# A change to a kernel

A Trainium2 kernel in Tile. Each change is traced through the code before it is run; then its result is given, and at the end why.

## The inputs

From the reference program:

~~~python
D_MODEL = 1024
BATCH = 1
SEQ = 512
DEPTH = 1
D_MIX = D_MODEL
N_MIXERS = 4
GROUP_W = D_MIX // N_MIXERS
HEAD_DIM = 64
N_HEADS_G = GROUP_W // HEAD_DIM
SSD_STATE = 128
SSD_CONV = 4
SSD_CHUNK = 128
RWKV_DECAY_LORA = 32
RWKV_A_LORA = 32
RWKV_GATE_LORA = 64
RWKV_GN_EPS = 64e-5
GLA_DK = GROUP_W // 2
GLA_HEAD_K = GLA_DK // N_HEADS_G
GLA_GATE_LORA = 16
GLA_GATE_TAU = 16.0
GLA_CHUNK = 64
MLSTM_CONV = 4
MLSTM_CHUNK = 64
N_EXPERTS = 32
TOP_K = 4
D_EXPERT = D_MODEL
SWIGLU_LIMIT = 7.0
SWIGLU_ALPHA = 1.702
EXPERT_BLOCK = 128
PLE_DIM = 256
DEEPNORM_ALPHA = (2 * DEPTH) ** 0.25
DEEPNORM_BETA = (8 * DEPTH) ** -0.25
LN_EPS = 1e-5
NORM_EPS = 1e-5
SSD_SPLITS = (GROUP_W, GROUP_W, SSD_STATE, SSD_STATE, N_HEADS_G)
RWKV_SPLITS = (GROUP_W, GROUP_W, GROUP_W, RWKV_DECAY_LORA, RWKV_A_LORA, RWKV_GATE_LORA)
GLA_SPLITS = (GLA_DK, GLA_DK, GROUP_W, GLA_GATE_LORA, GROUP_W)
MLSTM_SPLITS = (GROUP_W, GROUP_W, GROUP_W, N_HEADS_G, N_HEADS_G, GROUP_W)
~~~

The reference program's inputs, by name, type and shape:

~~~text
x: float32 [1, 512, 1024]
p: float32 [1, 1, 512, 256]
w_in: float32 [1, 1024, 3484]
w_out: float32 [1, 1024, 1024]
ln1_g: float32 [1, 1024]
ln1_b: float32 [1, 1024]
ssd_conv_w: float32 [1, 4, 512]
ssd_conv_b: float32 [1, 512]
ssd_a_log: float32 [1, 4]
ssd_dt_bias: float32 [1, 4]
ssd_d: float32 [1, 4]
ssd_norm_g: float32 [1, 256]
rwkv_mu: float32 [1, 896]
rwkv_w0: float32 [1, 256]
rwkv_w_up: float32 [1, 32, 256]
rwkv_a0: float32 [1, 256]
rwkv_a_up: float32 [1, 32, 256]
rwkv_g_up: float32 [1, 64, 256]
rwkv_k_k: float32 [1, 256]
rwkv_k_a: float32 [1, 256]
rwkv_r_k: float32 [1, 4, 64]
rwkv_ln_g: float32 [1, 256]
rwkv_ln_b: float32 [1, 256]
gla_gate_up: float32 [1, 16, 128]
gla_gate_b: float32 [1, 128]
gla_norm_g: float32 [1, 256]
mlstm_conv_w: float32 [1, 4, 512]
mlstm_conv_b: float32 [1, 512]
mlstm_i_b: float32 [1, 4]
mlstm_f_b: float32 [1, 4]
mlstm_norm_g: float32 [1, 256]
router_w: float32 [1, 1024, 32]
router_b: float32 [1, 32]
exp_w_gu: float32 [1, 32, 1024, 2048]
exp_b_gu: float32 [1, 32, 2048]
exp_w_down: float32 [1, 32, 1024, 1024]
exp_b_down: float32 [1, 32, 1024]
ple_gate_w: float32 [1, 1024, 1024]
ple_proj: float32 [1, 256, 1024]
ln2_g: float32 [1, 1024]
ln2_b: float32 [1, 1024]
~~~

## The kernel

This version passes the check below. Parts that the changes do not touch are left out, as marked.

~~~python
import math
from contextlib import ExitStack
import concourse.bass as bass
import concourse.tile as tile
from concourse import mybir
from concourse._compat import with_exitstack
F32 = mybir.dt.float32
F32R = mybir.dt.float32r
BF = mybir.dt.bfloat16
I32 = mybir.dt.int32
U32 = mybir.dt.uint32
AF = mybir.ActivationFunctionType
ALU = mybir.AluOpType
PSUM = bass.MemoryType.PSUM
# ... lines 15 to 17 left out
D = 1024
E = 32
NT = 4
KT = 8
C0 = math.exp(-0.5)
SLOTS = {"rb": 14, "xh": 8, "wr": 2, "wh": 2, "wl": 2, "zb": 4, "zc": 7, "yy": 2, "rc": 4, "rd": 6, "mc": 5, "md": 4}
BANKS = {"r": 2, "o": 1, "p": 2, "m": 3}
RING2 = 8
RING3, XG, AB = 8, 2, 2
NS = 3
BIG = 18
TURN = [0, 1] + sorted(range(2, 32), key=lambda r: (r - 1.5) / (BIG - 2) if r < BIG else (r - BIG + 0.7) / (32 - BIG))
GROUPS_OF = [NS if r < BIG else NS - 1 for r in range(32)]
OPT = {"conv": ("sx0",), "lnt": ("vv","va","aa","va"), "lov": ("zb",), "pl": (0,5,8,13,16,21), "pt": (), "em": 20, "wk": 6, "ml": 0, "hold": 0, "gm": (0,), "pe": 0, "order": "SABZDIgvLqmoM", "wm": (10,8,0), "bn": (), "ad": (), "rb": (2,0,3), "pf": {(0,1):15}, "ex": 4, "xq": 1, "aq": 1,  "ap": 2, "t1": (8,8), "pa": 1,  "op": ((2,1),(0,))}
# ... lines 32 to 34 left out
BI = {n: i for i, n in enumerate(BLOCKS)}
GROUPS = ["sz", "go", "mv", "gv", "mo"]
GI = {n: i for i, n in enumerate(GROUPS)}
PV = {}
def _pv(name, n):
    PV[name] = (sum(w for _, w in PV.values()), n)
# ... lines 41 to 43 left out
NPV = sum(w for _, w in PV.values())
@with_exitstack
def tile_hybrid_trunk(ctx: ExitStack, tc: tile.TileContext, A, out, dbg=None):
    nc = tc.nc
    v, s, g, pe, sy = nc.vector, nc.scalar, nc.gpsimd, nc.tensor, nc.sync
    const = ctx.enter_context(tc.tile_pool(name="const", bufs=1))
    dram = ctx.enter_context(tc.tile_pool(name="dram", bufs=1, space=DRAM))
# ... lines 51 to 59 left out
    x1d = dram.tile([T, D], F32, name="x1d")
    accd = dram.tile([T, D], F32, name="accd")
    ovt = dram.tile([128, E + 2], F32, name="ovt")
    ove = dram.tile([128, 1], I32, name="ove")
    R = {
# ... lines 65 to 67 left out
        "biasd": dram.tile([96, 3 * D], BF, name="biasd"),
        "sel": const.tile([96, E], BF, name="sel"),
        "iota": const.tile([128, 128], BF, name="iota"), "iotas": {NS: const.tile([128, 4, 32 * NS], BF, name="iotas")},
        "row": const.tile([128, 1], F32, name="row"), "own": const.tile([96, 1], F32, name="own"),
        "e32": const.tile([128, E], F32, name="e32"), "onb": const.tile([128, 128], BF, name="onb"), "trib": const.tile([128, 128], BF, name="trib"), "auxi": const.tile([128, NT, 2], BF, name="auxi"), "mx": const.tile([128, NT, 8], F32, name="mx"), "oh": const.tile([128, NT, 4, E], BF, name="oh"),
    }
    rbp = ctx.enter_context(tc.tile_pool(name="rbp", bufs=1, side="right"))
    with ExitStack() as mix:
        mixers(tc, nc, A, rbp, dram, mix, ctx, ident, ones, tri, x1d, accd, R, dbg)
    if dbg is not None and "acc" not in dbg:
        return
    moe(ctx, tc, nc, A, ident, rbp, R, x1d, accd, ovt, ove, out, dbg)
def _rsqrt(nc, pool, y, x, scale, eps, name):
# ... lines 81 to 83 left out
    if y.shape[-1] == 1:
# ... lines 85 to 87 left out
        for _ in range(3):
# ... lines 89 to 94 left out
    for _ in range(3):
# ... lines 96 to 98 left out
def mixers(tc, nc, A, rbp, dram, mix, ctx, ident, ones, tri, x1d, accd, R, dbg):
    v, s, g, pe, sy = nc.vector, nc.scalar, nc.gpsimd, nc.tensor, nc.sync
    mp = mix.enter_context(tc.tile_pool(name="mp", bufs=1))
    wk = mix.enter_context(tc.tile_pool(name="wk", bufs=1))
    wq = mix.enter_context(tc.tile_pool(name="wq", bufs=1))
    early = ExitStack()
    wrp = ctx.enter_context(tc.tile_pool(name="wrp", bufs=1, side="right"))
    wz = early.enter_context(tc.tile_pool(name="wz", bufs=1, side="right"))
    pg = mix.enter_context(tc.tile_pool(name="pg", bufs=1, space=PSUM))
    def tl(tag, shape, name, dtype=F32):
        return {"rb": rbp, "zb": wz, "zc": wz, "rd": wz, "wr": wrp, "yy": wq, "rc": wq, "mc": wq}.get(tag, wk).tile(shape, dtype, name=name, tag=tag, bufs=SLOTS[tag])
    def ps(tag, name):
        return pg.tile([128, 512], F32, name=name, tag=tag, bufs=BANKS[tag])
    def mm(o, l, r, start=True, stop=True, **kw):
        pe.matmul(o, l, r, start=start, stop=stop, **kw)
    def flat(t):
        return t.rearrange("p a b -> p (a b)")
    W2 = [128, 2, 512]
    def split(src, shape, name, hi="wh", lo="wl", raw="wr"):
        w = tl(raw, shape, name)
# ... lines 119 to 125 stand in the diff
    def warm(n):
        p = ps("m", "warm")
        for _ in range(n):
            mm(p, wt[:, 0:128], wt)
    wt = mp.tile([128, 512], BF, name="wt")
    v.memset(wt, 0.0)
    warm(OPT["wm"][0])
    w0 = wsplit(0)
    x2 = [split(A["xT"][:, 2 * h:2 * h + 2], W2, f"x{h}", "xh", "xh", "zb") for h in range(4)]
    xh, xl = [x[0] for x in x2], [x[1] for x in x2]
    pv = mp.tile([128, NPV], F32, name="pv")
    tv = mp.tile([128, 16], F32, name="tv")
    up = mp.tile([128, 256], F32, name="up")
    gup = mp.tile([128, 128], F32, name="gup")
    gv = mp.tile([128, 4, 256], F32, name="gv")
    for t_, n in ((pv, "pv"), (tv, "tv"), (up, "up")):
        nc.scalar.dma_start(t_, A[n])
    nc.scalar.dma_start(gup[96:112], A["gup"])
    nc.scalar.dma_start(flat(gv), A["gv"].to_broadcast([128, 1024]))
# ... lines 145 to 160 left out
    ris = tl("zb", W2, "ris")
# ... lines 162 to 165 left out
    for q in range(2):
        r = slice(64 * q, 64 * q + 64)
# ... lines 168 to 178 left out
    def proj(name):
        i = BI[name]
        wh, wl = w0 if i == 0 else wsplit(i)
        p = ps("p", "pj")
        n = 0
        for a, b in ((wh, xh), (wl, xh), (wh, xl)):
            for k in range(KT):
                if i == 0 and n in (2, 4, 6):
                    warm(OPT["wm"][1])
# ... lines 188 to 190 left out
    def projt(name):
        i = GI[name]
        w = [split(A["wT"][i, h], [128, 4, 256], "w") for h in range(2)]
        for c in range(NT):
            tk = slice(128 * c, 128 * c + 128)
            p = ps("p", "pt")
            n = 0
            for a, b in ((0, xh), (1, xh), (0, xl)):
                for k in range(KT):
                    mm(p[:, 0:256], b[k // 2][:, k % 2, tk], w[k // 4][a][:, k % 4], start=(n == 0), stop=(n == 3 * KT - 1))
# ... lines 201 to 203 left out
    def finish_tm(name, k, i, y, tag, pt="m"):
# ... lines 205 to 207 left out
        tk = slice(128 * i, 128 * i + 128)
        p = ps(pt, "yT")
# ... lines 210 to 212 left out
        s.activation(yh[:, :, tk], pp_, AF.Copy)
        R["done"] = v.tensor_sub(yl[:, :, tk], pp_, yh[:, :, tk].bitcast(F32)).ins
        if dbg is not None and name in dbg:
            sy.dma_start(dbg[name][128 * i:128 * i + 128], y)
    def rsqrt(y, x, scale, eps, name):
        _rsqrt(nc, mp, y, x, scale, eps, name)
    def shift_mix(p, i, dst):
        s.activation(dst, p, AF.Copy, scale=omu[:, i:i + 1])
        v.scalar_tensor_tensor(dst[:, 1:], p[:, :511], P("mu", i), dst[:, 1:], op0=ALU.mult, op1=ALU.add)
    HP = [(j, p, slice(64 * p, 64 * p + 64)) for j in range(2) for p in range(2)]
    def rwkv():
        lo = tl("rc", [128, 512], "lo")
# ... lines 225 to 250 left out
        ep, em, eex = tl("rb", W2, "ep"), tl("rb", W2, "em"), sgw
        s.activation(ep, cs, AF.Exp, scale=-C0 / 2)
        s.activation(em, cs, AF.Exp, scale=C0 / 2)
# ... lines 254 to 313 left out
        g.iota(iu, pattern=[[-1, 16], [1, 32]], base=0, channel_multiplier=0)
# ... lines 315 to 323 left out
        for t_, src in zip(td, (Tx, Tn)):
# ... lines 325 to 349 left out
        def turned(c):
            tk = slice(64 * c, 64 * c + 64)
            KT_, VU = tl("rd", [128, 256], "KT"), tl("rd", [128, 4, 64], "VU")
            p_ = ps("o", "kT")
            for j in range(2):
                pe.transpose(p_[:, 128 * j:128 * j + 128], KB[j][:, c].rearrange("p a b -> p (a b)"), ident)
                pe.transpose(p_[0:64, 256 + 128 * j:384 + 128 * j], rv_[:, j, tk], ident)
            s.activation(KT_, p_[:, 0:256], AF.Copy)
            s.activation(VU[0:64].rearrange("p a b -> p (a b)"), p_[0:64, 256:512], AF.Copy)
            return KT_, VU
        ahead = turned(0)
        for c in range(8):
# ... lines 362 to 367 left out
            pw = ps("r", "WO")
# ... lines 369 to 378 left out
            pu = ps("r", "U")
# ... lines 380 to 495 left out
    def wide(src, name, tag="mc"):
# ... lines 497 to 512 left out
    def ssd():
# ... lines 514 to 530 left out
        for c in range(NT):
            tk = slice(128 * c, 128 * c + 128)
# ... lines 533 to 580 left out
    def mlstm():
        mq, mk, vm = Z["mq"], Z["mk"], Z["mv"]
        csp, Gr, one, nm = (tl("rc", [128, 512], n) for n in ("csp", "Gr", "one", "nm"))
# ... lines 584 to 586 left out
        v.tensor_tensor_scan(nm, one, Gr, 0.0, op0=ALU.mult, op1=ALU.max)
# ... lines 588 to 592 left out
        for i in reversed(range(NT)):
# ... lines 594 to 634 left out
            v.tensor_reduce(rd[:, 2], h64_(y), axis=mybir.AxisListType.X, op=ALU.add)
# ... lines 636 to 638 left out
            v.tensor_reduce(rd[:, 3], h64_(sq), axis=mybir.AxisListType.X, op=ALU.add)
            rsqrt(rd[:, 4], rd[:, 3], 1.0 / 64, 1e-5, f"mr{i}")
            v.tensor_tensor(h64_(y), h64_(y), b64(rd[:, 4]), op=ALU.mult)
            (v if i in OPT["gm"] else g).tensor_mul(y, y, gv[:, 3])
            finish_tm("y_mlstm", 6, i, y, "rb", "o")
    def gla():
        vg = Z["gv"]
        la, ge, eq = Z["la"], Z["ge"], Z["eq"]
        qb = [tl("zb", [128, 2, 512], f"qb{i}") for i in range(2)]
# ... lines 648 to 650 left out
        for h in range(4):
            r = slice(32 * h, 32 * h + 32)
# ... lines 653 to 662 left out
        s.activation(flat(kdt), p, AF.Copy)
# ... lines 664 to 666 left out
        for c in range(7):
            i, cp = c // 2, c % 2
            r = slice(64 * cp, 64 * cp + 64)
# ... lines 670 to 676 left out
        for c in range(NT):
            tk = slice(128 * c, 128 * c + 128)
            p = ps("m", "ga")
            for i in range(2):
                mm(p[:, 256 * i:256 * i + 256], ki[:, tk], qb[i][:, :, tk])
            at = tl("mc", [128, 4, 128], "at")
            v.tensor_tensor(at, p.rearrange("p (h t) -> p h t", h=4), mbd[:, None].to_broadcast([128, 4, 128]),
                            op=ALU.mult)
            po = ps("m", "go")
            for h in range(4):
                mm(po[:, 64 * h:64 * h + 64], at[:, h], vg[:, c, 64 * h:64 * h + 64], start=(h == 0), stop=(h == 3),
                   skip_group_check=True)
            for cp in range(2):
                if c == 0 and cp == 0:
                    continue
                t64 = slice(128 * c + 64 * cp, 128 * c + 64 * cp + 64)
# ... lines 693 to 700 left out
            v.tensor_reduce(gr[:, 0], h64_(sq), axis=mybir.AxisListType.X, op=ALU.add)
# ... lines 702 to 705 left out
    def biases():
        it = tl("md", [128, 128], "it", I32)
        g.iota(it, pattern=[[1, 128]], base=1, channel_multiplier=0)
        v.tensor_copy(R["iota"], it)
        v.tensor_copy(R["iotas"][NS], R["iota"][:, None, 0:32 * NS].to_broadcast([128, 4, 32 * NS]))
        v.tensor_scalar(i32f, it[:, 0:E], -1.0, None, op0=ALU.add)
        g.iota(it[:, 0:1], pattern=[[1, 1]], base=0, channel_multiplier=1)
        v.tensor_copy(R["row"], it[:, 0:1])
        v.tensor_copy(trib, tri)
        v.tensor_copy(onb, ones)
        for i in range(NT):
            g.memset(R["auxi"][:, i, 0:1], 128.0 * i - EMPTY)
        g.tensor_copy(R["auxi"][:, :, 1:2], R["row"][:, :, None].to_broadcast([128, NT, 1]))
        for q in range(3):
            v.tensor_copy(R["sel"][32 * q:32 * q + 32], ident[32 * q:32 * q + 32, 32 * q:32 * q + 32])
            v.tensor_scalar(R["own"][32 * q:32 * q + 32], R["row"][32 * q:32 * q + 32], 32.0 * q, None, op0=ALU.subtract)
        v.tensor_copy(R["e32"], i32f)
        for c in range(6):
            cc = slice(512 * c, 512 * c + 512)
            b0, bb = tl("mc", [96, 512], "b0"), tl("md", [96, 512], "bb", BF)
            for q in range(3):
# ... lines 727 to 733 stand in the diff
    xt, L = [], {}
    def residual():
        for n in ("ln1_g", "ln1_b"):
            L[n] = tl("xh", [128, D], n)
            sy.dma_start(L[n], A[n].to_broadcast([128, D]))
        L["rw"] = tl("mc", [128, KT, E], "rw")
        sy.dma_start(L["rw"], A["rw"])
        L["lgt"] = tl("md", [128, NT, E], "lgt")
        L["rb"] = mp.tile([128, E], F32, name="rb")
        sy.dma_start(L["rb"], A["rb"].to_broadcast([128, E]))
        lnT = mp.tile([128, 2, KT], F32, name="lnT")
        sy.dma_start(lnT, A["lnT"])
        L["rwg"] = tl("md", [128, KT, E], "rwg")
# ... lines 747 to 753 left out
        v.tensor_add(L["rb"], L["rb"], p[:, 0:E])
        s.activation(L["rs"], p[:, E:2 * E], AF.Copy)
        for i in range(NT):
            xt.append(tl("xh", [128, D], f"xt{i}"))
            sy.dma_start(xt[i], A["xt"][:, i])
            s.activation(xt[i], xt[i], AF.Copy, scale=ALPHA)
    def mixed(p, i, kq, w, first, last):
        tk = slice(128 * i, 128 * i + 128)
        for kk in range(2):
            for y, u in ((0, 0), (1, 0), (0, 1)):
                mm(p, Y[kq][y][:, kk, tk], w[u][:, kk], start=(first and kk + y + u == 0), stop=(last and kk + u == 2))
    def added(p, i, h, total=None):
        hs = slice(512 * h, 512 * h + 512)
# ... lines 767 to 770 left out
    def wout(h, kq, *tags):
        return split(A["wO"][h, kq], [128, 2, 512], "wo", *tags)
    seq = ["rb"] * 7 + ["r2"] * RING2 + ["rb"] * (SLOTS["rb"] - 9) + ["wr"] * 2 + ["r3"] * RING3 + ["rb"] * 2
    room = {**SLOTS, "r2": RING2, "r3": RING3, "pp": NT}
    def raw(look=False):
        n = R["n"]
        if n < len(seq) + OPT["ex"]:
            tag = (seq[:-2] + ["pp"] * OPT["ex"] + seq[-2:])[n]
        else:
            tag = seq[(n - OPT["ex"]) % len(seq)]
        if look:
            return tag, R["at"].get(tag, 0) % room[tag]
        R["n"] += 1
        R["at"][tag] = R["at"].get(tag, 0) + 1
        return R["pools"][tag].tile([128, D], F32, name="w", tag=tag, bufs=room[tag])
    def ahead(n):
        for _ in range(n):
            R["taken"].append(raw(look=True))
            w = raw()
            sy.dma_start(w, A["we"][0, len(R["pre"])])
            R["pre"].append(w)
    R["pre"], R["raw"], R["n"], R["at"], R["taken"] = [], raw, 0, {}, []
    R["peek"] = lambda: raw(look=True)
    def outproj():
        for h in range(2):
            banks = {}
            for n, kqs in enumerate(((2, 1), (0,))):
                w = [wout(h, kq) for kq in kqs]
                ahead(OPT["pf"].get((n, h), 0))
                for i in reversed(range(NT)):
                    if n == 0:
                        banks[i] = ps("pr"[i % 2], "mix")
                    for kq, u in zip(kqs, w):
                        mixed(banks[i], i, kq, u, kq == 2, kq == 0 and not (h == 1 and OPT["hold"]))
                    if n == 1 and not (h == 1 and OPT["hold"]):
                        added(banks[i], i, h)
# ... lines 807 to 815 left out
    def norm1(i):
        for h in range(2):
            if h == 1 and OPT["hold"]:
                p = banks[i]
                mixed(p, i, 3, w3[h], False, True)
            else:
                p = ps("m" if OPT["hold"] else "pr"[(i + h) % 2], "mix")
                mixed(p, i, 3, w3[h], True, True)
            added(p, i, h, st[:, i, h:h + 1])
        v.tensor_scalar(ag[:, i, 0:1], st[:, i, 0:1], st[:, i, 1:2], -1.0 / D, op0=ALU.add, op1=ALU.mult)
        s.activation(mp.tile([128, D], BF, name="dev", tag="SS"), xt[i], AF.Square, bias=ag[:, i, 0:1], accum_out=ag[:, i, 1:2])
        rsqrt(rs[:, i, 0:1], ag[:, i, 1:2], 1.0 / D, 1e-5, f"ln{i}")
# ... lines 828 to 847 left out
    def router(i):
        lgt, oh = L["lgt"], R["oh"]
        xT = tl("xh", [128, KT, 128], "xT")
# ... lines 851 to 859 left out
        v.scalar_tensor_tensor(lgt[:, i], lgt[:, i], rs[:, i, 0:1], L["rb"], op0=ALU.mult, op1=ALU.add)
# ... lines 861 to 864 left out
        with nc.allow_low_precision(reason="sums of one 1 and three 0"):
# ... lines 866 to 887 left out
    todo = {"S": small, "A": xs, "B": bc, "Z": lambda: group("sz", "silu"), "D": ssd, "I": biases, "g": go,
            "v": lambda: group("gv", "value"), "L": gla, "q": qk, "m": mvs, "o": lambda: group("mo", "tanh", "rb"),
            "M": mlstm}
    for c in OPT["order"]:
        todo[c]()
    early.close()
    R["bp"] = ctx.enter_context(tc.tile_pool(name="bp", bufs=1, side="right"))
    R["bias"] = R["bp"].tile([96, 3 * D], BF, name="bias")
    R["ring2"] = ctx.enter_context(tc.tile_pool(name="ring2", bufs=RING2, side="right"))
    R["pools"] = {"rb": rbp, "wr": wrp, "r2": R["ring2"]}
    if late:
# ... lines 899 to 901 left out
        ahead(OPT["pf"].get(3, 0))
        sy.dma_start(R["bias"], R["biasd"])
    if not late:
        return
    for i in reversed(range(NT)):
        norm1(i)
        if OPT["ap"] == 1 and i < NT - 1:
            apply1(i + 1)
        router(i)
        if OPT["ap"] == 0:
            apply1(i)
    for i in {0: (), 1: (0,), 2: (3, 2, 1, 0), 3: (0, 3, 2, 1)}[OPT["ap"]]:
        apply1(i)
    if OPT["aq"] >= 2:
        with tc.issue_after(L["x", 0]):
            for i in reversed(range(OPT["aq"] - 2, NT)):
                s.dma_start(accd[128 * i:128 * i + 128], xt[i])
    ranked(nc, R, ps("r", "rank"), mskb)
def ranked(nc, R, p, mskb, order=lambda m: m):
    mm = lambda o, l, r, start, stop: order(nc.tensor.matmul(o, l, r, start=start, stop=stop))
# ... lines 922 to 930 left out
def moe(ctx, tc, nc, A, ident, rbp, R, x1d, accd, ovt, ove, out, dbg):
    v, s, g, pe, sy = nc.vector, nc.scalar, nc.gpsimd, nc.tensor, nc.sync
    ring2, bias = R["ring2"], R["bias"]
    xp = ctx.enter_context(tc.tile_pool(name="xp", bufs=1))
    xg = [xp.tile([128, D], F32, name=f"xg{i}", tag=f"xg{i}") for i in range(XG)]
    g.memset(xg[0], 0.0)
    ep = ctx.enter_context(tc.tile_pool(name="ep", bufs=1))
    hp = ctx.enter_context(tc.tile_pool(name="hp", bufs=1))
    dp = ctx.enter_context(tc.tile_pool(name="dp", bufs=2))
    R["pools"]["r3"] = ctx.enter_context(tc.tile_pool(name="ring3", bufs=RING3))
    tp = ctx.enter_context(tc.tile_pool(name="tp", bufs=1))
    R["pools"]["pp"] = tp
    ppt = []
    pp = ctx.enter_context(tc.tile_pool(name="pp", bufs=1, space=PSUM))
    def bank(tag, name):
        return pp.tile([128, 512], F32, name=name, tag=tag, bufs={"tr": 2, "gu": 3, "dn": 3}[tag])
    accq = accd.rearrange("t (c n) -> (t c) n", c=4)
    ixt = ep.tile([96, E], I32, name="ixt")
    ixs = ep.tile([128, E, NS], I32, name="ixs")
    gate = ep.tile([128, E, NS], F32, name="gate")
# ... lines 951 to 953 left out
    def onehots(e, pool):
        n = GROUPS_OF[e]
        pt = pool.tile([128, NT, 128 * NS], BF, name="pt")
        for i in range(NT):
            v.tensor_scalar(pt[:, i, 0:128 * n], R["iotas"][n].rearrange("p c t -> p (c t)"),
                            R["rankm"][:, i, e:e + 1], None, op0=ALU.is_equal)
        return pt
    def picked(e, pt, rhs, n, tokens, quarters):
        p = bank("tr", "tr")
        ns, m = GROUPS_OF[e], None
        if quarters:
            for s_ in range(ns):
                for i in range(NT):
                    m = ordered(pe.matmul(p[:, 8 * s_:8 * s_ + n], pt[:, i, s_:128 * ns:ns], rhs(i), start=(s_ == 0 and i == 0),
                                          stop=(s_ == ns - 1 and i == NT - 1), skip_group_check=True))
        x = None
        if tokens:
            for i in range(NT):
                m = ordered(pe.matmul(p[0:32 * ns, 32:34], pt[:, i, 0:32 * ns], rhs(i)[:, 0:2], start=(not quarters and i == 0),
                                      stop=(i == NT - 1), skip_group_check=True))
            t = dp.tile([96, 1], F32, name="tokn")
            v.tensor_scalar(t[0:32 * ns], p[0:32 * ns, 33:34], EMPTY, None, op0=ALU.add)
            x = v.tensor_tensor(ixt[0:32 * ns, e:e + 1], p[0:32 * ns, 32:33], t[0:32 * ns], op=ALU.add)
        if quarters:
            d = dp.tile([128, NS, 5], F32, name="d")
            v.tensor_copy(d[:, 0:ns, 0:n], p[:, 0:8 * ns].rearrange("p (a b) -> p a b", b=8)[:, :, 0:n])
            t = dp.tile([128, NS], F32, name="tok")
            v.tensor_add(t[:, 0:ns], d[:, 0:ns, 0], d[:, 0:ns, 1])
            v.tensor_scalar(ixs[:, e, 0:ns], t[:, 0:ns], 4.0, off, op0=ALU.mult, op1=ALU.add)
            t = dp.tile([128, NS], F32, name="gsum")
            v.tensor_add(t[:, 0:ns], d[:, 0:ns, 2], d[:, 0:ns, 3])
# ... lines 985 to 990 stand in the diff
        return m
    def first():
        m, x = picked(0, onehots(0, dp), lambda i: R["auxi"][:, i], 2, True, False)
        return m.ins, x.ins, load(0)
    eid, eii = ep.tile([128, E], F32, name="eid"), ep.tile([128, E], I32, name="eii")
    sel2, marks = ep.tile([96, E], BF, name="sel2"), ep.tile([128, NT, E], BF, name="marks")
    def listed():
        n = 32 * (NS - 1)
        R["iotas"][NS - 1] = ep.tile([128, 4, n], BF, name="iotas2")
        g.tensor_copy(R["iotas"][NS - 1], R["iota"][:, None, 0:n].to_broadcast([128, 4, n]))
        e32, add = R["e32"], dict(axis=mybir.AxisListType.X, op=ALU.add)
        row = lambda t: t[:, None].to_broadcast([128, E, E])
        col = lambda t: t[:, :, None].to_broadcast([128, E, E])
# ... lines 1004 to 1008 left out
        big = lambda: dp.tile([128, E, E], BF, name="big", bufs=1)
# ... lines 1010 to 1012 left out
        oh = R["oh"].rearrange("p i a e -> p (i a) e")
        t = big()[:, 0:4 * NT]
        v.tensor_tensor(t, oh, pos[:, None].to_broadcast([128, 4 * NT, E]), op=ALU.mult)
# ... lines 1016 to 1018 left out
        with nc.allow_low_precision(reason="sums of one 1 and three 0"):
# ... lines 1020 to 1026 left out
    def gates():
        mx, oh = R["mx"], R["oh2"]
# ... lines 1029 to 1031 left out
        v.tensor_reduce(gs, gt, axis=mybir.AxisListType.X, op=ALU.add)
        v.reciprocal(gs, gs)
        v.scalar_tensor_tensor(gt, gt, 1.0 / ALPHA, gs[:, :, None].to_broadcast([128, NT, 4]), op0=ALU.mult, op1=ALU.mult)
        og = dp.tile([128, NT, 4, E], F32, name="big", bufs=1)
        v.tensor_tensor(og, oh, gt[:, :, :, None].to_broadcast([128, NT, 4, E]), op=ALU.mult)
        gw = ep.tile([128, NT, E], F32, name="gw")
        v.tensor_reduce(gw, og.rearrange("p t a e -> p t e a"), axis=mybir.AxisListType.X, op=ALU.add)
# ... lines 1039 to 1044 left out
    def dispatch(e):
        picked(e, onehots(e, dp), lambda i: R["aux"][:, i, e], 5, e > 0, True)
    def load(e):
        n = 32 * GROUPS_OF[e]
        return g.indirect_dma_start(out=xg[TURN.index(e) % XG][0:n], out_offset=None, in_=x1d,
                                    in_offset=bass.IndirectOffsetOnAxis(ap=ixt[0:n, e:e + 1], axis=0),
                                    bounds_check=T - 1, oob_is_err=False).ins
    ring, kept, waits, place = [], {}, {}, {}
    def unit(tag_of, src):
        if R["pre"]:
            ring.append(R["pre"].pop(0))
# ... lines 1056 to 1059 left out
            return False
        w = R["raw"]()
        if isinstance(src, tuple):
            j, u = src
            if j not in place:
                place[j] = nc.values_load(eii[0:1, TURN[j]:TURN[j] + 1], engines=[mybir.EngineType.SP], min_val=0, max_val=E - 1)
            sy.dma_start(w[:, None], A["we"][bass.ds(place[j], 1), u].rearrange("o p n -> p o n"))
        else:
            sy.dma_start(w, src)
        waits[tag, n] = len(ring)
        ring.append(w)
        return True
    srcs = []
    for e in range(E):
# ... lines 1074 to 1079 stand in the diff
        waits[tag, n] = i
    def pump():
        while len(ring) < len(srcs) and unit(None, srcs[len(ring)]):
            pass
    for i in range(len(srcs)):
        kept[i] = False
    def used(i):
        kept[i] = True
        pump()
    def turned(sources, name):
        p = bank("tr", "tr")
        out = []
        for n, src in enumerate(sources):
            for j in range(2):
                ordered(pe.transpose(p[:, 256 * n + 128 * j:256 * n + 128 * j + 128], src[:, 128 * j:128 * j + 128], ident))
        for n, nm in enumerate(name):
            t = hp.tile([128, 2, 128], F32, name=nm, tag="h", bufs=2 * NS)
            s.activation(t.rearrange("p a b -> p (a b)"), p[:, 256 * n:256 * n + 256], AF.Copy)
            out.append(t)
        return out
    def tokens(j):
        n = 32 * GROUPS_OF[TURN[j]]
        t = hp.tile([128, KT, 96], F32, name="x", tag="x", bufs=2)
        for h in range(2):
            p = bank("tr", "tr")
            for k in range(4):
                c = 512 * h + 128 * k
                ordered(pe.transpose(p[:, n * k:n * k + n], xg[j % XG][0:n, c:c + 128], ident[0:n, 0:n]))
            s.activation(t[:, 4 * h:4 * h + 4, 0:n], p[:, 0:4 * n].rearrange("p (k n) -> p k n", k=4), AF.Copy)
        return t
    def opened(e, tag, o, w):
        p = bank(tag, tag)
        sel = (R["sel"] if e < 2 else sel2)[:, TURN[e]:TURN[e] + 1].to_broadcast([96, 32])
        for c in range(4):
            with tc.issue_after(mm0) if e == 0 else ExitStack():
                ordered(pe.matmul(p[32 * c:32 * c + 32, 0:w], sel, bias[:, o + w * c:o + w * c + w], start=True, stop=False,
                                  tile_position=(0, 32 * c)))
        return p
    def up(p, e, xT, g_, ks, last):
        for k in ks:
            for c in range(4):
                w = ring[base(e) + 2 * k + c // 2][:, 512 * (c % 2):512 * (c % 2) + 512]
                ordered(pe.matmul(p[32 * c:32 * c + 32], xT[:, k, g_:32 * GROUPS_OF[TURN[e]]:GROUPS_OF[TURN[e]]], w,
                                  start=False, stop=(k == KT - 1), tile_position=(0, 32 * c)))
            if last:
                used(base(e) + 2 * k)
                used(base(e) + 2 * k + 1)
    def down(p, e, hT, ks, last):
        m = None
        for k in ks:
            for c in range(4):
                w = ring[base(e) + 16 + k][:, 256 * c:256 * c + 256]
                m = ordered(pe.matmul(p[32 * c:32 * c + 32, 0:256], hT[:, k % 2, 32 * (k // 2):32 * (k // 2) + 32], w,
                                      start=False, stop=(k == KT - 1), tile_position=(0, 32 * c)))
            if last:
# ... lines 1135 to 1141 stand in the diff
        v.scalar_tensor_tensor(b, b, 1.0, a, op0=ALU.add, op1=ALU.mult)
        v.tensor_mul(b, b, c)
        return b
    def put(e, s_, p):
# ... lines 1146 to 1168 stand in the diff
        v.memset(cap[:, 0:BIG], 32.0 * NS)
        v.memset(cap[:, BIG:E], 32.0 * NS - 32)
        v.tensor_sub(over, R["cnt"], cap)
        for b in range(4):
            v.tensor_scalar(fl[:, b], over, 128.0 * b, None, op0=ALU.is_gt)
        f2 = lambda t: t.rearrange("p a b -> p (a b)")
        on = ep.tile([128, 4 * E], F32, name="oon")
        v.memset(on, 1.0)
        v.tensor_tensor_scan(f2(pos), on, f2(fl), 0.0, op0=ALU.mult, op1=ALU.add)
        tot = ep.tile([128, 1], I32, name="otot")
        v.tensor_copy(tot, pos[:, 3, E - 1:E])
        v.tensor_scalar(pos, pos, R["row"], -1.0, op0=ALU.subtract, op1=ALU.add)
        v.scalar_tensor_tensor(M, pos, 0.0, fl, op0=ALU.is_equal, op1=ALU.mult)
        tab = ep.tile([128, E + 2], F32, name="otab")
# ... lines 1183 to 1187 left out
        v.tensor_reduce(tab[:, E:E + 1], f2(M), axis=mybir.AxisListType.X, op=ALU.add)
        idx = M[:, 0]
        v.tensor_mul(idx, eid, tab[:, 0:E])
        v.tensor_reduce(tab[:, E + 1:E + 2], idx, axis=mybir.AxisListType.X, op=ALU.add)
        ei = ep.tile([128, 1], I32, name="oei")
        v.tensor_copy(ei, tab[:, E + 1:E + 2])
        sy.dma_start(ovt, tab)
        sy.dma_start(ove, ei)
        row = ep.tile([1, 128], I32, name="orow")
        sy.dma_start(row, ove.rearrange("p o -> o p"))
        return tot, row
    def overflow(then):
        with tc.tile_pool(name="ov", bufs=1) as ov:
            n = nc.values_load(tot[0:1, 0:1], min_val=0, max_val=24)
            with tc.For_i(0, n, 1) as j:
                e = nc.values_load(row[0:1, bass.ds(j, 1)], engines=[mybir.EngineType.SP], min_val=0, max_val=E - 1)
                tab = ov.tile([128, E + 2], F32, name="tab")
                sy.dma_start(tab, ovt[bass.ds(j, 1)].to_broadcast([128, E + 2]))
# ... lines 1206 to 1209 left out
                v.tensor_reduce(rk[:, :, 0], w32, axis=mybir.AxisListType.X, op=ALU.add)
                v.tensor_scalar(rk[:, :, 0], rk[:, :, 0], tab[:, E:E + 1], None, op0=ALU.subtract)
                for q in range(3):
                    v.tensor_tensor(w32, R["aux"][:, :, :, 2 + q], oneh, op=ALU.mult)
                    v.tensor_reduce(rk[:, :, 1 + q], w32, axis=mybir.AxisListType.X, op=ALU.add)
# ... lines 1215 to 1217 left out
                pt = ov.tile([128, NT, 128], BF, name="pt")
                p = bank("tr", "tr")
                for i in range(NT):
                    v.tensor_scalar(pt[:, i], R["iota"], rk[:, i, 0:1], None, op0=ALU.is_equal)
                    pe.matmul(p[:, 0:5], pt[:, i], ax[:, i], start=(i == 0), stop=(i == NT - 1))
# ... lines 1223 to 1228 left out
                def big(name):
                    return ring2.tile([128, D], F32, name=name, tag="r2", bufs=RING2)
                x = big("x")
                g.memset(x, 0.0)
                g.indirect_dma_start(out=x, out_offset=None, in_=x1d,
                                     in_offset=bass.IndirectOffsetOnAxis(ap=gi_, axis=0),
                                     bounds_check=T - 1, oob_is_err=False)
                def turn_(src, n, name):
                    t = big(name).rearrange("p (k t) -> p k t", t=128)
                    for h in range(n // 4):
                        p = bank("tr", "tr")
                        for k in range(4):
                            pe.transpose(p[:, 128 * k:128 * k + 128], src[:, 512 * h + 128 * k:512 * h + 128 * k + 128],
# ... lines 1242 to 1244 left out
                def product(ps, xT, units, view, o):
                    for k in range(KT):
                        wt = big("wt")
                        sy.dma_start(wt[:, None], A["we"][bass.ds(e, 1), units[k]].rearrange("o p n -> p o n"))
                        for i in range(2):
                            pe.matmul(ps[i], xT[:, k], view(wt, i), start=(k == 0), stop=(k == KT - 1))
                    bb = big("bb")
                    sy.dma_start(bb, A["bias"][bass.ds(e, 1), o:o + D].to_broadcast([128, D]))
                    for i in range(2):
                        t = view(bb, i)
                        v.tensor_add(t, t, ps[i].rearrange("p (c n) -> p c n", n=256))
                    return bb
                gl_ = lambda t, i: t.rearrange("p (c g n) -> p c g n", c=2, g=2)[:, :, i]
                dn_ = lambda t, i: t.rearrange("p (i c n) -> p i c n", i=2, c=2)[:, i]
                xT = turn_(x, KT, "xT")
                act = big("act")
                for h in range(2):
                    ps = [bank("gu", f"gu{i}") for i in range(2)]
                    gl = product(ps, xT, range(h, 16, 2), gl_, D * h)
# ... lines 1264 to 1270 left out
                hT = turn_(act, KT, "hT")
                ps = [bank("dn", f"dn{i}") for i in range(2)]
                y = product(ps, hT, range(16, 24), dn_, 2 * D)
                v.tensor_scalar(y, y, d[:, 3:4], None, op0=ALU.mult)
                g.indirect_dma_start(out=accd, out_offset=bass.IndirectOffsetOnAxis(ap=gi_, axis=0),
                                     in_=y, in_offset=None, compute_op=ALU.add, bounds_check=T - 1, oob_is_err=False)
                then()
    mm0, ix0, ld0 = first()
    pump()
    state["pin"] = True
    xT = tokens(0)
    with tc.issue_after(ix0), tc.issue_after(ld0):
        g.dma_start(accd, x1d)
        for t in xg[1:]:
            g.memset(t, 0.0)
        listed()
    for j in range(E):
# ... lines 1288 to 1309 stand in the diff
                dispatch(r_)
# ... lines 1311 to 1350 stand in the diff
        for h in range(2):
            p = bank("tr", "tr")
            for k in range(4):
                pe.transpose(p[:, 128 * k:128 * k + 128], src[:, 512 * h + 128 * k:512 * h + 128 * k + 128], ident)
            p = p.rearrange("p (k t) -> p k t", t=128)
            s.activation(hi[:, 4 * h:4 * h + 4], p, AF.Copy, scale=ALPHA)
# ... lines 1357 to 1365 stand in the diff
        hs = []
        for i in range(NT):
            hs.append(ring2.tile([128, D], F32, name=f"h{i}", tag="r2", bufs=RING2))
            for n in (slice(0, 512), slice(512, D)):
                hl = sy.dma_start(hs[i][:, n], accd[128 * i:128 * i + 128, n]).ins
            if dbg is not None and "acc" in dbg:
                sy.dma_start(dbg["acc"][128 * i:128 * i + 128], hs[i])
        if not l2:
            l2.extend(xp.tile([128, D], F32, name=n, tag=f"xg{i}") for i, n in enumerate(("l2g", "l2b")))
            for t_, n in zip(l2, ("ln2_g", "ln2_b")):
                with tc.issue_after(hl):
                    sy.dma_start(t_, A[n].to_broadcast([128, D]))
        for i in range(NT):
            hT = transposed(hs[i])
            cuts = [slice(0, 512), slice(512, D)] if i < NT - 1 else [slice(0, 512), slice(512, 768), slice(768, D)]
            st = tl.tile([128, 3, 6], F32, name="st", bufs=2)
            q = None
            for h, n in enumerate(cuts):
                w = n.stop - n.start
                p = bank("gu", "gu")[:, :w]
                with tc.issue_after(q) if i and h else ExitStack():
                    for k in range(KT):
                        (xh, xl), (wh, wl) = [t[:, k] for t in hT], [t[:, n] for t in wg[k]]
                        pe.matmul(p, xh, wh, start=(k == 0), stop=False)
                        pe.matmul(p, xl, wh, start=False, stop=False)
                        q = pe.matmul(p, xh, wl, start=False, stop=(k == KT - 1)).ins
                a = dp.tile([128, 512], F32, name="sg", tag="gs"[h % 2] + "t", bufs=1)[:, :w]
                s.activation(a, p, AF.Sigmoid)
                v.tensor_mul(a, a, ppt[i][:, n])
                v.scalar_tensor_tensor(hs[i][:, n], hs[i][:, n], ALPHA, a, op0=ALU.mult, op1=ALU.add)
                v.bn_stats(st[:, h], hs[i][:, n])
            ag = tl.tile([128, 4], F32, name="ag", bufs=2)
            v.bn_aggr(ag[:, 0:2], st[:, 0:len(cuts)].rearrange("p a b -> p (a b)"))
            _rsqrt(nc, tl, ag[:, 2:3], ag[:, 1:2], 1.0, 1e-5, f"ln2{i}")
            for h in range(2):
                n = slice(512 * h, 512 * h + 512)
                v.scalar_tensor_tensor(hs[i][:, n], hs[i][:, n], ag[:, 0:1], l2[0][:, n], op0=ALU.subtract, op1=ALU.mult)
                v.scalar_tensor_tensor(hs[i][:, n], hs[i][:, n], ag[:, 2:3], l2[1][:, n], op0=ALU.mult, op1=ALU.add)
                sy.dma_start(out[0, 128 * i:128 * i + 128, n], hs[i][:, n])
# ... lines 1405 to 1412 left out
def _lay_out(inp, experts=True):
# ... lines 1414 to 1417 left out
    r["xT"] = x.T.reshape(KT, 128, T).transpose(1, 0, 2)
    r["xt"] = x.reshape(NT, 128, D).transpose(1, 0, 2)
# ... lines 1420 to 1427 left out
    small = np.zeros((D, 128), w.dtype)
# ... lines 1429 to 1449 left out
    r["up"] = np.concatenate([a["rwkv_w_up"][0], a["rwkv_a_up"][0], a["rwkv_g_up"][0]], 0)
# ... lines 1451 to 1453 left out
    for o, n in (("rb", "router_b"), ("ln1_g", "ln1_g"), ("ln1_b", "ln1_b"), ("ln2_g", "ln2_g"), ("ln2_b", "ln2_b")):
        r[o] = a[n]
    r["lnT"] = np.stack([a[n][0].reshape(KT, 128).T for n in ("ln1_g", "ln1_b")], 1)
    bg = a["exp_b_gu"][0].reshape(E, 2, 4, 256).transpose(0, 2, 1, 3).reshape(E, 2 * D)
    r["bias"] = np.concatenate([bg, a["exp_b_down"][0]], 1)
    if experts:
        gu = a["exp_w_gu"][0].reshape(E, KT, 128, 2, 2, 2, 256).transpose(0, 1, 4, 2, 5, 3, 6).reshape(E, 16, 128, D)
        r["we"] = np.concatenate([gu, a["exp_w_down"][0].reshape(E, KT, 128, D)], 1)
    r["pT"] = a["p"][0, 0].T.reshape(2, 128, T).transpose(1, 0, 2).reshape(128, 2 * T)
    r["pproj"] = a["ple_proj"][0].reshape(2, 128, D)
    r["pgw"] = a["ple_gate_w"][0].reshape(KT, 128, D)
    return {k: np.ascontiguousarray(v) for k, v in r.items()}
def kernel(**inputs):
# ... lines 1467 to 1472 left out
    arrays, A = {}, {}
    for name, a in _lay_out({n: inputs[n] for n in _INS}).items():
        arrays[f"in_{name}_dram"] = a
        A[name] = nc.dram_tensor(f"in_{name}_dram", a.shape, _mybir.dt.from_np(a.dtype), kind="ExternalInput").ap()
    outs = []
    for i, (shape, dtype) in enumerate(_OUTS):
        dt = _mybir.dt.from_np(_np.dtype(dtype))
        outs.append(nc.dram_tensor(f"out_{i}_dram", shape, dt, kind="ExternalOutput").ap())
# ... lines 1481 to 1484 left out
~~~

## The check

Each version is built for the chip and then run in the instruction-level simulator with its race detector on. The run must end, and the outputs must be finite and agree with the reference within bounds. A version can fail by a data race, a semaphore race, a deadlock, NaN or inf, wrong values, a read of memory that it has not written, or a refusal by the build. The simulator fills memory that was never written with NaN and refuses most reads of bytes that still belong to an earlier tile. Tile gives a tile its slot at its first write; tiles of one tag take their slots in the order in which the code first writes them, while other ready work may be reordered; a deadlock over slots is found when the kernel is built. The race detector takes semaphore waits and drains, with what follows from them, as order. Queue order serves between TensorE's matmuls and transposes, except in the row-tile case below; on another engine it does not order a compute instruction's write after an earlier compute instruction's read, whatever the distance. It also counts as data races, when nothing orders them, two engines on one PSUM bank and 32-partition quadrant, reads included; two matmuls from different row tiles of one tiling mode into one bank and quadrant; and two Pool instructions in which different Q7 cores both read or both write the same 16 partitions, the cores being counted from each operand's start partition. A wait on an engine's compute instruction covers its earlier compute instructions. Most reads of SBUF or PSUM bytes last written under another tensor's name are refused, padding included.

## Change 1, to the kernel above

~~~diff
--- before.py
+++ after.py
@@ -119,7 +119,7 @@
         sy.dma_start(w, src)
         wh, wl = tl(hi, shape, name + "h", F32R), tl(lo, shape, name + "l", F32R)
         s.activation(wh, w, AF.Copy)
-        (v if (raw if raw == "zb" else name[:2]) in OPT["lov"] else g).tensor_sub(wl, w, wh.bitcast(F32))
+        v.tensor_sub(wl, w, wh.bitcast(F32))
         return wh, wl
     def wsplit(i):
         return split(A["wA"][i], [128, KT, 128], "w")
@@ -727,7 +727,7 @@
                 sy.dma_start(b0[32 * q:32 * q + 32], A["bias"][:, cc])
             s.activation(bb, b0, AF.Copy)
             for n in (64, 32):
-                g.tensor_sub(b0[0:n], b0[0:n], bb[0:n])
+                v.tensor_sub(b0[0:n], b0[0:n], bb[0:n])
                 s.activation(bb[0:n], b0[0:n], AF.Copy)
             sy.dma_start(R["biasd"][:, cc], bb)
     late = dbg is None or "x1" in dbg or "acc" in dbg
@@ -985,6 +985,15 @@
             v.tensor_add(gate[:, e, 0:ns], t[:, 0:ns], d[:, 0:ns, 4])
         return m, x
     state = {"pin": False}
+    wg = []
+    def gateweights():
+        for k in range(KT):
+            w = ring[len(srcs) - KT + k]
+            pool, tag, n = [(R["pools"]["r3"], "r3", RING3), (R["pools"]["wr"], "wr", SLOTS["wr"])][k] if k < 2 else (rbp, "rb", SLOTS["rb"])
+            hi, lo = (pool.tile([128, D], F32R, name=x, tag=tag, bufs=n) for x in ("wh", "wl"))
+            s.activation(hi, w, AF.Copy)
+            v.tensor_sub(lo, w, hi.bitcast(F32))
+            wg.append((hi, lo))
     def ordered(m):
         if state["pin"]:
             tc.keep_in_program_order(m)
@@ -1074,6 +1083,7 @@
         if e == OPT["em"]:
             srcs += [A["pT"], A["pproj"][0], A["pproj"][1]]
         srcs += [A["we"][e, u] if e < 2 else (e, u) for u in range(24)]
+    srcs += [A["pgw"][k] for k in range(KT)]
     base = lambda e: 24 * e + (3 if e >= OPT["em"] else 0)
     npre = len(R["pre"])
     for i, (tag, n) in enumerate(R["taken"]):
@@ -1135,7 +1145,7 @@
                 used(base(e) + 16 + k)
         return m
     def swiglu(p):
-        a, b, c = (dp.tile([128, 256], F32, name=n, tag=n, bufs=AB) for n in "abc")
+        a, b, c = (dp.tile([128, 256], F32, name=n, tag=n, bufs={"a": AB, "b": NS, "c": 1}[n]) for n in "abc")
         v.tensor_scalar(a, p[:, 0:256], 7.0, None, op0=ALU.min)
         s.activation(c, a, AF.Sigmoid, scale=1.702)
         v.tensor_scalar(b, p[:, 256:512], 7.0, -7.0, op0=ALU.min, op1=ALU.max)
@@ -1146,23 +1156,32 @@
         y = dp.tile([128, 256], F32, name="y", bufs=4)
         r = TURN[e]
         last = s.activation(y, p[:, 0:256], AF.Copy, scale=gate[:, r, s_:s_ + 1]).ins
-        return last, g.indirect_dma_start(out=accq, out_offset=bass.IndirectOffsetOnAxis(ap=ixs[:, r, s_:s_ + 1], axis=0),
+        x = g.indirect_dma_start(out=accq, out_offset=bass.IndirectOffsetOnAxis(ap=ixs[:, r, s_:s_ + 1], axis=0),
                                           in_=y, in_offset=None, compute_op=ALU.add, bounds_check=4 * T - 1,
                                           oob_is_err=False).ins
-    def embed():
+        for o in added if s_ else ():
+            tc.declare_no_dep(x, o, reason="groups of one expert's slots hold different tokens, so they add to different rows")
+        if not s_:
+            added.clear()
+        added.append(x)
+        for o in added[-2:-1]:
+            tc.add_manual_dep(x, o.name, mybir.DependencyInfo(mybir.DependencyClass.NoSync, mybir.DependencyReason.DATA), reason="order")
+        return last
+    added = []
+    def embed(i, tag):
         at = base(OPT["em"]) - 3
         pT, *pw = ring[at:at + 3]
-        for i in range(NT):
-            ppt.append(tp.tile([128, D], F32, name=f"pp{i}", tag="pp", bufs=NT))
-            tk = slice(128 * i, 128 * i + 128)
-            for h in range(2):
-                p = bank("gu", "emb")
-                n = slice(512 * h, 512 * h + 512)
-                for k in range(2):
-                    ordered(pe.matmul(p, pT[:, 512 * k:512 * k + 512][:, tk], pw[k][:, n], start=(k == 0), stop=(k == 1)))
-                s.activation(ppt[i][:, n], p, AF.Copy)
-        for i in range(3):
-            used(at + i)
+        ppt.append(tp.tile([128, D], F32, name=f"pp{i}", tag="pp", bufs=NT))
+        tk = slice(128 * i, 128 * i + 128)
+        for h in range(2):
+            p = bank(tag, "emb")
+            n = slice(512 * h, 512 * h + 512)
+            for k in range(2):
+                ordered(pe.matmul(p, pT[:, 512 * k:512 * k + 512][:, tk], pw[k][:, n], start=(k == 0), stop=(k == 1)))
+            s.activation(ppt[i][:, n], p, AF.Copy)
+        if i == NT - 1:
+            for i in range(3):
+                used(at + i)
     def blocks():
         fl, pos, M = (ep.tile([128, 4, E], F32, name=n) for n in ("ofl", "opos", "oM"))
         cap, over = (ep.tile([128, E], F32, name=n) for n in ("ocap", "over"))
@@ -1288,22 +1307,20 @@
         r, more = TURN[j], j + 1 < E
         ns = GROUPS_OF[r]
         act, hT, nxt = [], [], None
-        def upper(g_):
-            pu = opened(j, "gu", 0, 512)
-            last = g_ == ns - 1
-            if last:
-                up(pu, j, xT, g_, range(4), True)
-                hT.extend(turned(act, ["h"] * len(act)))
-                up(pu, j, xT, g_, range(4, KT), True)
-            else:
-                up(pu, j, xT, g_, range(KT), False)
-            act.append(swiglu(pu))
+        if j and more:
+            load(TURN[j + 1])
+        if j == OPT["em"]:
+            embed(0, "dn")
+        pu = [opened(j, "gu", 0, 512) for _ in range(ns)]
+        for k in range(KT - 2):
+            for g_ in range(ns):
+                up(pu[g_], j, xT, g_, [k], g_ == ns - 1)
+            if j == OPT["em"] and k == 3:
+                embed(1, "dn")
+        for g_ in range(ns):
+            up(pu[g_], j, xT, g_, range(KT - 2, KT), g_ == ns - 1)
+            act.append(swiglu(pu[g_]))
         if j == 0:
-            pu = [opened(j, "gu", 0, 512) for _ in range(ns)]
-            for k in range(KT):
-                for g_ in range(ns):
-                    up(pu[g_], j, xT, g_, [k], g_ == ns - 1)
-            act += [swiglu(p) for p in pu]
             ranked(nc, R, bank("tr", "tr"), marks, ordered)
             gates()
             for r_ in TURN[:3]:
@@ -1311,40 +1328,29 @@
                 if r_ == TURN[1]:
                     load(r_)
             tot, row = blocks()
-            hT.extend(turned(act[:-1], ["h"] * (ns - 1)))
-        else:
-            upper(0)
-            if ns > 2:
-                upper(1)
-            if j + 2 < E:
-                dispatch(TURN[j + 2])
-            if more:
-                load(TURN[j + 1])
-            upper(ns - 1)
+        elif j + 2 < E:
+            dispatch(TURN[j + 2])
         if j == OPT["em"]:
-            embed()
+            embed(2, "dn")
+        hT.extend(turned(act[:ns - 1], ["h"] * (ns - 1)))
+        if more and j:
+            nxt = tokens(j + 1)
+        hT.extend(turned(act[ns - 1:], ["h"]))
+        pd = []
         for g_ in range(ns):
-            pd = opened(j, "dn", 2048, 256)
-            if g_ == ns - 2:
-                down(pd, j, hT[g_], range(5), False)
-                hT += turned(act[-1:], ["h"])
-                if more:
-                    nxt = tokens(j + 1)
-                down(pd, j, hT[g_], range(5, KT), False)
-            else:
-                down(pd, j, hT[g_], range(KT), g_ == ns - 1)
-            last, put_ = put(j, g_, pd)
+            pd.append(opened(j, "dn", 2048, 256))
+            down(pd[g_], j, hT[g_], range(3), g_ == ns - 1)
+        for k in range(3, KT):
+            for g_ in range(ns):
+                down(pd[g_], j, hT[g_], [k], g_ == ns - 1)
+        if j == OPT["em"]:
+            embed(3, "gu")
+        if more and not j:
+            nxt = tokens(j + 1)
+        for g_ in range(ns):
+            last = put(j, g_, pd[g_])
         xT = nxt
     state["pin"] = False
-    turn = [0]
-    def weights(src, pools, q=sy):
-        turn[0] += 1
-        w = ring2.tile([128, D], F32, name="w", tag="r2", bufs=RING2)
-        q.dma_start(w, src)
-        hi, lo = (pools[i][0].tile([128, D], F32R, name=x, tag=pools[i][1], bufs=pools[i][2]) for i, x in enumerate(("wh", "wl")))
-        s.activation(hi, w, AF.Copy)
-        (g if turn[0] % 8 in OPT['pt'] else v).tensor_sub(lo, w, hi.bitcast(F32))
-        return hi, lo
     r3 = R["pools"]["r3"]
     def transposed(src):
         hi, lo = (r3.tile([128, KT, 128], F32R, name="h" + x, tag="r3", bufs=RING3) for x in "hl")
@@ -1357,9 +1363,11 @@
             v.scalar_tensor_tensor(lo[:, 4 * h:4 * h + 4], p, ALPHA, hi[:, 4 * h:4 * h + 4].bitcast(F32), op0=ALU.mult,
                                    op1=ALU.subtract)
         return hi, lo
-    with tc.issue_after(last), tc.issue_after(put_):
-        wg = [weights(A["pgw"][k], ((rbp, "rb", SLOTS["rb"]),) * 2 if k < SLOTS["rb"] // 2 else ((r3, "r3", RING3),) * 2,
-                      q=sy if k < OPT["wk"] else g) for k in range(KT)]
+    with tc.issue_after(last):
+        gateweights()
+    p = bank("gu", "warm")
+    for _ in range(32):
+        tc.keep_in_program_order(pe.matmul(p, R["iota"], R["oh"].rearrange("p i a e -> p (i a e)"), start=True, stop=True))
     tl = ctx.enter_context(tc.tile_pool(name="tl", bufs=1))
     l2 = []
     def finish():
~~~

### Trace

1. The hunks in order.
- H1, `split`: the `wl` subtraction is now on VectorE for all tags.
- H2, `biases`: the `b0` subtraction moves to VectorE.
- H3: new `gateweights`, which reads the last 8 `ring` units and makes `hi`/`lo` under tags r3 (k=0), wr (k=1), rb (k=2..7).
- H4: `srcs` gains 8 `pgw` units, loaded through `raw`.
- H5, `swiglu`: bufs a=2, b=3, c=1 (earlier 2 each).
- H6, `put`: `declare_no_dep` and a NoSync edge between the scatters into `accq`; `embed(i, tag)` handles one token tile.
- H7: up projection with all groups open (PSUM gu, 3 banks); `load` moves to the top; `embed(0..1,"dn")`.
- H8: `dispatch`, `turned`, `tokens` reordered; all dn banks open at once; `embed(3,"gu")`; `weights` removed.
- H9: `gateweights` under `issue_after(last)`; 32 warm matmuls into a gu bank.

2. H1, H2. All operands are SBUF and start at partition 0, so both inputs share a quadrant. VectorE already writes an F32R `wl` in the "zb" case, and `bb[0:n]` is read as bf16, which is legal. Tile adds the waits. Closed.

3. Do the raw `pgw` units get slots? `len(seq)` = 7+8+5+2+8+2 = 32, with rb 14, r2 8, wr 2, r3 8, which equals `room`. `len(srcs)` = 768+3+8 = 779, so `pgw` takes n = 771..778. The tag is `seq[(n-4)%32]`: 767%32 = 31 gives rb; 768..774 give seq[0..6], all rb. All eight raw units are rb tiles.
In the steady cycle each raw tile reuses the slot of unit n−32, that is 739..746. `base(31)` = 747, so these are down units of expert 30 (base 723, down 739..746). They are marked `used` during expert 30, so `pump` can emit the loads then. Lines 1056 to 1059 of `unit` are left out. Expert 31 uses 747..770, tags seq[7..30]: r2×8 (747..754), rb×5 (755..759), wr×2, r3×8 (762..769), rb (770).

4. Do the `hi`/`lo` tiles get slots? Live rb tiles at the end are 755..759, 770 and 771..778, which makes 14. After expert 31 ends, six become free.
- k=0: two r3 slots, free after the down matmuls; raw 771 is released, 7 rb free.
- k=1: two wr slots (760, 761, up weights, released); raw 772 is released, 8 free.
- k=2: takes 2, releases 773, 7 free. k=3: 6. k=4: 5. k=5: 4. k=6: 3. k=7: takes 2 of 3, releases 778.
Would a strict rotation block? The 12 new rb tiles would take the slots of 755..759, 770, 771..776 in order. k=2: 755, 756. k=3: 757, 758. k=4: 759, 770. k=5: 771, 772. k=6: 773, 774 (read at k=2, 3). k=7: 775, 776 (read at k=4, 5). No tile needs the slot of its own source or a later one. r3 keeps 6 slots for `transposed`, which needs 2 per token tile; earlier k=7 also held two r3 slots. No cycle forms.

5. `base` and `embed`. At e=20 the three embed units come first (480..482) and `base(20)` = 483, so `at` = 480. They are now held until `embed(3)` at the end of expert 20. Expert 20 needs 483..506; unit n waits on n−32, so 506 waits on 474, an expert 19 unit. The first unit blocked is 512, which belongs to expert 21 (base 507) and is needed only after `used(480..482)`. `ppt` takes four pp slots whose raw tiles served early experts only. Each `ppt[i]` is written in both halves before `finish`.

6. PSUM banks at j=20. TURN[20] may have ns=3. dn: `embed(0)` uses two tiles in turn, freed once the previous `put` copies ran; each is released by its ScalarE copy, which needs only a pp slot. `embed(1)` at k=3 and `embed(2)` follow the same path, then three `pd` fill the 3 banks. gu: three `pu` fill 3 banks and are released by `swiglu` before `embed(3,"gu")`. Accumulation: every group has its own bank; `opened` issues `start=True` per column quadrant and the interleaved matmuls are on other banks, so no written-bits are cleared under a group. All `up` and `down` matmuls use row tile 0.

7. `swiglu` bufs. All three `b` can be alive before `turned(act[:ns-1])`, and b=3 gives each a slot. `c` with one slot: group g+1's sigmoid waits for `v.tensor_mul(b, b, c)` of group g, which precedes it in program order. dp changes by +1 KiB −1 KiB per partition, net zero. hT needs ns of the 6 "h" slots; "x" holds `xT` and `nxt` in 2.

8. `load` at the top. For j≥1 `load(TURN[j+1])` writes `xg[(j+1)%2]` and reads `ixt[:, TURN[j+1]]`. j=1: TURN[2] was dispatched at j=0 (`TURN[:3]`). j=2: TURN[3] was dispatched at j=1. j=30: TURN[31] at j=29. The buffer was last read by `tokens(j-1)`, emitted in trip j−2 or earlier; Tile orders the overwrite. At j=0, `load(TURN[1])` precedes `tokens(1)`, which stands after the down matmuls. Closed.

9. The scatters. Do unordered accumulating DMAs touch the same rows? The Trainium skill, "DMA: Bandwidth & Descriptors", states that nothing holds the bytes between the read and write of an accumulating DMA, so overlap would be a real race. In `picked`, group s_ uses `pt[:, i, s_:128*ns:ns]`; column m holds rank (m mod 32·ns)+1, so each group has the ranks of one residue mod ns, and partition p covers quarter p//32. Rows `4*token+off` differ between groups. An empty slot sums to no one-hot; column 4 and `off` stand in lines left out, and `load` shows the EMPTY scheme pushing such indices past `bounds_check`, where `oob_is_err=False` drops them.
Across experts: s_=0 of expert j+1 keeps its tracked dependencies. Does it wait for all three scatters of j, or only the last? `declare_no_dep` removes only pairs inside one expert, and the same page warns that completion of a later DMA does not imply an earlier one. Whether Tile retains groups 0 and 1 as writers is builder behaviour, not printed. Groups 1 and 2 of j+1 keep their own edges to expert j's scatters, and the NoSync edge queues them behind group 0's waits. The same question applies to `finish` reading `accd`. This stays possible, not shown.

10. H9. The warm matmul has stationary `R["iota"]` [128,128] bf16 and moving `R["oh"]` flattened to 4·4·32 = 512 columns, one bank. Both are const tiles, written in `biases` and `router` and already read by `listed`. The output is never read; the bank is released after the last matmul. Removing `issue_after(put_)` drops only a GpSimd queue edge, and `gateweights` has no GpSimd work. `added` is defined before the first `put` call.

11. Weighing. Slot counts close on both allocation orders, banks fit, shapes are legal and every read has an earlier writer. No fault is certain. The riskiest new access is the pair of scatters into `accq` left unordered by `declare_no_dep`; the stride `s_:128 * ns:ns` makes their rows disjoint, and `bounds_check=4 * T - 1` drops empty slots. A race across experts is the remaining possibility. The forecast is a pass.

Verdict before the run: it passes the check (chance of passing: 66 in 100).

### Result

The version failed with a data race.

~~~text
RaceCondition: Single-core race (core 0)
READ(accd_68) without proper synchronization with prior op WRITE(accd_68) that updates DMASW0_49 to 64, but this READ only waited on DMASW0_49 >= 48. Both are SDMA packets (numbered per (queue, engine) ring, over the whole run, in the order their producers registered them): prior is packet #24 on SWDGE queue 0 (qPoolDynamic) engine 6; current is packet #26 on SWDGE queue 0 (qPoolDynamic) engine 5: different SDMA engines of one queue, and nothing but a waited semaphore orders packets across engines. Remedy: wait the earlier DMA's semaphore before issuing the later one, or keep every packet of o [cut]
Prior Instruction I-6153 :  PL DMACopy wait:S[DMASW0_49]>=48 out=[dt.float32@accd_68_set:[[256, 2048], [1, 256]]] in=[dt.float32@y_6149_set:[[256, 128], [1, 256]], dt.int32@ixs_3832_set+57:[[96, 128], [1, 1]], R[Pool_val_2047_6151]] queue=qPoolDynamic mode=Copy oob_is_err=False cce_op=AluOpType.add single_packet=False ant_dge_precooked=False  update:S[DMASW0_49]+=16
Current Instruction I-6530 :  PL DMACopy wait:S[Activation_49]>=346 out=[dt.float32@accd_68_set:[[256, 2048], [1, 256]]] in=[dt.float32@y_6526_set:[[256, 128], [1, 256]], dt.int32@ixs_3832_set+12:[[96, 128], [1, 1]], R[Pool_val_2047_6528]] queue=qPoolDynamic mode=Copy oob_is_err=False cce_op=AluOpType.add single_packet=False ant_dge_precooked=False  update:S[DMASW2_49]+=16
~~~

## Trying a fix

Step 9 left this open: in `ixs`, offset 57 is row 19, group 0 (trip 5), and offset 12 is row 4, group 0 (trip 6). I-6530 can start before I-6153 brings DMASW0_49 to 64. The wait must cover every earlier scatter; `finish` needs likewise. One `y` tile per expert supplies it through ScalarE.

~~~diff
--- before.py
+++ after.py
@@ -1154,5 +1154,7 @@
         return b
     def put(e, s_, p):
-        y = dp.tile([128, 256], F32, name="y", bufs=4)
+        if not s_:
+            ys[:] = [dp.tile([128, NS, 256], F32, name="y", bufs=1)]
+        y = ys[0][:, s_]
         r = TURN[e]
         last = s.activation(y, p[:, 0:256], AF.Copy, scale=gate[:, r, s_:s_ + 1]).ins
@@ -1160,13 +1162,14 @@
                                           in_=y, in_offset=None, compute_op=ALU.add, bounds_check=4 * T - 1,
                                           oob_is_err=False).ins
-        for o in added if s_ else ():
+        for o in added if s_ and e < E - 1 else ():
             tc.declare_no_dep(x, o, reason="groups of one expert's slots hold different tokens, so they add to different rows")
         if not s_:
             added.clear()
         added.append(x)
-        for o in added[-2:-1]:
+        for o in added[-2:-1] if e < E - 1 else ():
             tc.add_manual_dep(x, o.name, mybir.DependencyInfo(mybir.DependencyClass.NoSync, mybir.DependencyReason.DATA), reason="order")
         return last
     added = []
+    ys = []
     def embed(i, tag):
         at = base(OPT["em"]) - 3
~~~

The first ScalarE copy of an expert takes the only `y` slot, so it waits for every scatter that read the previous tile; each scatter waits for its copy and inherits that. The last expert's two groups keep their tracked order, so `finish` follows both. `y` shrinks from 4 KiB to 3 KiB per partition. The remaining risks are a dependency that the tracker dropped elsewhere and a second fault in the reordered loop or in the gate weights. Chance of passing: 77 in 100.

The patched version passed the check.

The run bears out that the missing order was between the scatters of different experts. The patched version was not run on a chip. The patch cures the fault, also for `finish`, though no run tested that part alone. It asks more than the rows need: each expert's `y` copies now wait for the previous expert's scatters, so that overlap is given up, as is the last expert's between its own two scatters. That the scatters of one expert touch different rows, on which the kept `declare_no_dep` rests, depends in part on `off` and other lines left out.

## Why change 1 failed

The deciding rule stands in the Trainium skill, "DMA: Bandwidth & Descriptors": only a waited completion semaphore orders two DMAs, and a shared engine or queue is no substitute. In the passing kernel each scatter into `accq` depended on the one before, so the chain ordered them all; `tc.declare_no_dep(x, o, ...)` cut it, and the `NoSync` edge orders only issue. By that page a chip can lose an addition in such an overlap (not run).

The trace in hindsight. Step 9 asked the right question, "Does it wait for all three scatters of j, or only the last?", and left it "possible, not shown". It also asserted that groups 1 and 2 "keep their own edges to expert j's scatters", which nothing printed supports. Step 11 ranked the disjoint pair inside one expert as riskiest and forecast a pass over the open question.

The printed code names no wait on every earlier writer once the chain is cut: `added.clear()` drops the previous expert's scatters, and the only manual edge, over `added[-2:-1]`, is `NoSync` and stays inside one expert. With the warning that step 9 cited itself, group 0's completion had no waiter that the code shows before the next expert's first scatter; the reuse of its `y` slot, with `bufs=4`, comes only four scatters later. The patched version supplies one through the single slot of `y`.

Step 6 left open whether three groups are live at j=20. `TURN[20]` is 26, which has two; the bank count closes either way.

To carry over. When `declare_no_dep` frees DMAs that write one tensor from each other, find for each of them, not only the last, the completion wait that orders the next overlapping accumulate or read. A `NoSync` edge orders issue and does not count as that wait.
